# A change to a kernel

A Trainium2 kernel in raw Bass. Each change is traced through the code before it is run; then its result is given, and at the end why.

## The inputs

From the reference program:

~~~python
D_MODEL = 1024
BATCH = 1
SEQ = 256
DEPTH = 2
DEC_BATCH = 8
DEC_SEQ = 8
PAST_LEN = 2048
PAGE_SIZE = 128
MIX_WIDTH = D_MODEL
A_WIDTH = MIX_WIDTH // 2
B_WIDTH = MIX_WIDTH - A_WIDTH
CHUNK_A = 128
A_HEADS = 4
A_HEAD_DIM = A_WIDTH // A_HEADS
B_EXPAND = 128
B_HEADS = B_WIDTH // B_EXPAND
B_DK = B_EXPAND
B_DV = B_WIDTH // B_HEADS
B_QK = B_HEADS * B_DK
CHUNK_B = 64
IN_COLS = 2 * A_WIDTH + 2 * B_QK + 2 * B_WIDTH
SPLITS = [A_WIDTH, 2 * A_WIDTH, 2 * A_WIDTH + B_QK, 2 * A_WIDTH + 2 * B_QK, 2 * A_WIDTH + 2 * B_QK + B_WIDTH]
D_FF = 2816
N_EXPERTS = 8
TOP_K = 2
N_DENSE = (DEPTH + 1) // 2
N_MOE = DEPTH // 2
ALPHA = (2.0 * DEPTH) ** 0.25
BETA = (8.0 * DEPTH) ** -0.25
LN_EPS = 1e-5
RMS_EPS = 1e-6
kernel_name = "hymba_gmlp_hgrn2_deepnorm_adaln_moe_step"
_drawn_inputs = setup_inputs
def setup_inputs(seed: int = 0) -> dict:
    key = jax.random.key(seed)
    ks = jax.random.split(key, 32)
    def nrm(k, shape, scale):
        return jax.random.normal(k, shape, jnp.float32) * scale
    d = D_MODEL
    gate_offset = jnp.concatenate([jnp.zeros((2 * d,), jnp.float32), jnp.ones((d,), jnp.float32),
                                   jnp.zeros((2 * d,), jnp.float32), jnp.ones((d,), jnp.float32)])
    return {
        'x_prompt': nrm(ks[0], (BATCH, SEQ, d), 1.0),
        'x_sample': nrm(ks[1], (DEC_BATCH, DEC_SEQ, d), 1.0),
        'state_hgrn': nrm(ks[2], (DEPTH, DEC_BATCH, B_HEADS, B_DK, B_DV), 0.5),
        'c_prompt': nrm(ks[3], (BATCH, d), 1.0),
        'c_sample': nrm(ks[4], (DEC_BATCH, d), 1.0),
        'w_ada': nrm(ks[5], (DEPTH, d, 6 * d), 0.2 * d ** -0.5),
        'b_ada': nrm(ks[6], (DEPTH, 6 * d), 0.02) + gate_offset,
        'w_in': nrm(ks[7], (DEPTH, d, IN_COLS), d ** -0.5),
        'w_out': nrm(ks[8], (DEPTH, MIX_WIDTH, d), BETA * MIX_WIDTH ** -0.5),
        'a_ln_w': 1.0 + nrm(ks[9], (DEPTH, A_WIDTH), 0.02),
        'a_ln_b': nrm(ks[10], (DEPTH, A_WIDTH), 0.02),
        'a_ws': nrm(ks[11], (DEPTH, A_HEADS, CHUNK_A, CHUNK_A), CHUNK_A ** -0.5),
        'a_bs': 1.0 + nrm(ks[12], (DEPTH, A_HEADS, CHUNK_A), 0.02),
        'lb_logits': nrm(ks[13], (DEPTH, B_QK), 0.5),
        'b_norm_w': 1.0 + nrm(ks[14], (DEPTH, B_DV), 0.02),
        'ln1_w': 1.0 + nrm(ks[15], (DEPTH, d), 0.02),
        'ln1_b': nrm(ks[16], (DEPTH, d), 0.02),
        'ln2_w': 1.0 + nrm(ks[17], (DEPTH, d), 0.02),
        'ln2_b': nrm(ks[18], (DEPTH, d), 0.02),
        'w_ff_gate': nrm(ks[19], (N_DENSE, d, D_FF), d ** -0.5),
        'w_ff_up': nrm(ks[20], (N_DENSE, d, D_FF), d ** -0.5),
        'w_ff_down': nrm(ks[21], (N_DENSE, D_FF, d), BETA * D_FF ** -0.5),
        'w_router': nrm(ks[22], (N_MOE, d, N_EXPERTS), d ** -0.5),
        'e_gate': nrm(ks[23], (N_MOE, N_EXPERTS, d, D_FF), d ** -0.5),
        'e_up': nrm(ks[24], (N_MOE, N_EXPERTS, d, D_FF), d ** -0.5),
        'e_down': nrm(ks[25], (N_MOE, N_EXPERTS, D_FF, d), BETA * D_FF ** -0.5),
    }
def setup_inputs(seed=0):
    import zlib
    import numpy as np
    out = dict(_drawn_inputs(seed))
    spreads = {}
    factors = {'a_ln_w': 8.018, 'a_ln_b': 8.204, 'a_bs': 4.836, 'b_norm_w': 6.038}
    for name, (base, spread) in spreads.items():
        noise = np.random.default_rng([zlib.crc32(name.encode()), seed]).standard_normal(out[name].shape)
        drawn = base * np.exp(spread * noise) if base else spread * noise
        out[name] = __import__('jax').numpy.asarray(drawn.astype(out[name].dtype))
    for name, factor in factors.items():
        out[name] = (out[name] * factor).astype(out[name].dtype)
    return out
~~~

## The kernel

This version passes the check below. Parts that the changes do not touch are left out, as marked.

~~~python
from contextlib import ExitStack
import concourse.bass as bass
from concourse import mybir
ALU = mybir.AluOpType
ACT = mybir.ActivationFunctionType
AX = mybir.AxisListType
F32 = mybir.dt.float32
F32R = mybir.dt.float32r
I32 = mybir.dt.int32
P = 128
class Signal:
    def __init__(self, sem, per=1, base=0):
        self.sem, self.per, self.base = sem, per, base
    def at(self, turn, i=0):
        return turn * self.per + (self.base + i + 1)
def hybrid_trunk(nc, x_prompt, x_sample, state_hgrn, c_prompt, c_sample, w_ada, b_ada, w_in, w_out,
# ... lines 17 to 19 left out
    D = x_prompt.shape[2]
    TP = x_prompt.shape[1]
    NB, DS = x_sample.shape[0], x_sample.shape[1]
    TS = NB * DS
    T = TP + TS
    DEPTH = w_ada.shape[0]
    KD = D // P
# ... lines 27 to 29 left out
    DFF = w_ff_gate.shape[2]
    ALPHA = (2.0 * DEPTH) ** 0.25
    LN_EPS, RMS_EPS = 1e-5, 1e-6
    NM = 6 * KD
    NC = 1 + NB
# ... lines 35 to 40 left out
    CW = 256
    SLOT = KD * CW
    NFC = DFF // CW
# ... lines 44 to 48 left out
    NADA = 6 * D // CW
# ... lines 50 to 79 left out
    NALL = DEPTH * NADA
# ... lines 81 to 87 left out
    LATE = 6
    NEARLY = NALL - 2 * LATE
# ... lines 90 to 121 left out
    with ExitStack() as ctx:
        def sb(name, shape, dt=F32, c=ctx):
            return c.enter_context(nc.sbuf_tensor(name, shape, dt))
        def signal(name, per=1, base=0):
            return Signal(ctx.enter_context(nc.semaphore(name)), per, base)
# ... lines 127 to 129 left out
        xT = sb("xT", [P, KD, T])
        ident = sb("ident", [P, P])
        ones = sb("ones", [P, P])
        col_iota = sb("col_iota", [P, P])
        rep8 = sb("rep8", [DS, TS])
        same_seq = sb("same_seq", [TS, TS])
# ... lines 136 to 142 stand in the diff
        lbv = sb("lbv", [P, DEPTH, 2, H])
        lnA = sb("lnA", [P, DEPTH, 4 * KD])
# ... lines 145 to 148 left out
        nmean = wide[:, 0:T]
# ... lines 150 to 157 left out
        with ExitStack() as c1:
# ... lines 159 to 166 left out
            S = sb("S", [P, H, T], c=c1)
# ... lines 168 to 186 left out
            ms, rs = vmv, vstat
        with ExitStack() as c2:
# ... lines 189 to 191 left out
            with ExitStack() as cx:
                sb("lnx_pad", [P, (NT * NE * P - 4 * T)], c=cx)
                lnx = sb("lnx", [P, 4, T], c=cx)
# ... lines 195 to 207 left out
            before = sb("before", [P, P], c=c2)
# ... lines 209 to 219 left out
        with ExitStack() as c3:
            xtok = sb("xtok", [P, NT, D], c=c3)
            crow = sb("crow", [NC, D], c=c3)
# ... lines 223 to 225 left out
        with ExitStack() as c5:
            xg0 = [sb("xg0_hi", [P, KD, 2 * P], F32R, c=c5), sb("xg0_lo", [P, KD, 2 * P], F32R, c=c5)]
            aT_hi = sb("aT_hi", [P, 4, P], F32R, c=c5)
# ... lines 229 to 235 stand in the diff
        prep_in = signal("prep_in")
        consts = signal("consts")
# ... lines 238 to 305 left out
        sh_mm = signal("sh_mm", 2)
        sh_ready = signal("sh_ready", 2)
# ... lines 308 to 319 stand in the diff
        g_mm = signal("g_mm", 2)
        g_read = signal("g_read", 2)
# ... lines 322 to 366 left out
        f_rs = signal("f_rs")
# ... lines 368 to 373 stand in the diff
        def chunk_source(kind, l, c):
            if kind == "ada":
# ... lines 376 to 385 left out
        def slot_as(slot, kind):
            if kind == "down":
                return slot.rearrange("p (j n) -> p j n", n=D)
            return slot.rearrange("p (k n) -> p k n", n=2 * CW if kind == "ada" else CW)
# ... lines 390 to 451 left out
        def _(pool):
            count = [0]
            def link(ins):
                count[0] += 1
                ins.then_inc(pool_link.sem, 1)
                pool.wait_ge(pool_link.sem, count[0])
# ... lines 458 to 479 left out
            link(pool.affine_select(out=in_seq[:], in_=ones[0:TS, 0:NB], compare_op=ALU.is_ge, fill=0.0, base=0,
# ... lines 481 to 483 left out
            link(pool.tensor_tensor(in_half[:], in_seq[:, 0:NB // 2], in_seq[:, NB // 2:NB], ALU.add))
# ... lines 485 to 487 left out
            link(pool.affine_select(out=lower_e[:], in_=ones[:, 0:NE * NE].rearrange("p (i j) -> p i j", j=NE),
# ... lines 489 to 500 stand in the diff
                                       ALU.subtract).then_inc(less_mean.sem, 1)
            for l in range(DEPTH):
# ... lines 503 to 519 left out
                if l == 0:
                    pool.wait_ge(ada_used.sem, NEARLY)
# ... lines 522 to 557 left out
            for i, n in enumerate(POOL_OUT):
# ... lines 559 to 562 left out
                pool.tensor_tensor(xtok[0:nt, t, cols], xtok[0:nt, t, cols], ln_rows[0:nt, 1, cols], ALU.add).then_inc(out_done[n].sem, 1)
# ... lines 564 to 585 left out
        def ada_wide(p):
            return wide[:] if p < NEARLY // 2 else accT[:].rearrange("p k t -> p (k t)")[:, 0:2 * CW]
# ... lines 588 to 595 left out
        def sum_banks(i):
            return (bank[1], bank[2]) if i else (bank[7], bank[6])
        @block.tensor
        def _(pe):
            def split_mm(out, xh, xl, wh, wl, start, stop, w_moves=False):
# ... lines 601 to 603 left out
                    return pe.matmul(out, xl, wh, start=False, stop=stop)
                pe.matmul(out, wh, xh, start=start, stop=False)
# ... lines 606 to 612 stand in the diff
                if half == 0 and before_it:
# ... lines 614 to 627 stand in the diff
                pe.wait_ge(ada_row.sem, p + 1)
                for m in range(4):
                    last = pe.transpose(bank[ada_bank(p)][:, m * P:(m + 1) * P], ada_wide(p)[:, m * P:(m + 1) * P], ident[:])
                last.then_inc(ada_T.sem, 1)
                adas[0] += 1
            def ada_group(l, w, m):
                for i in group_ada.get((w, m), []) if l == 0 else []:
                    ada(i)
# ... lines 636 to 643 left out
            def win_first(l):
                parts_ = [(split_chunk(("win", l, WIN_ORDER[w])), w, m) for w in range(2) for m in range(2)]
                for kk in range(KD):
                    if kk % 2 == 0:
                        pe.wait_ge(h_lo.sem, h_lo.at(l, kk // 2))
                    for (wh, wl), w, m in parts_:
                        cols = slice(m * P, (m + 1) * P)
                        last = split_mm(bank[1 + 2 * w + m][:, 0:T], act_hi[:, kk, :], act_lo[:, kk, :],
                                        wh[:, kk, cols], wl[:, kk, cols], kk == 0, kk == KD - 1)
# ... lines 653 to 658 stand in the diff
                n_proj[0] += 4
            def win(l, w):
                wh, wl = split_chunk(("win", l, WIN_ORDER[w]))
                tok = WIN_ORDER[w] // 2 in (1, 4)
                for m in range(NT if tok else 2):
                    pe.wait_ge(proj_read.sem, n_proj[0] - 1)
                    b = proj_bank(n_proj[0])
                    for kk in range(KD):
# ... lines 667 to 670 left out
                        else:
                            cols = slice(m * P, (m + 1) * P)
# ... lines 673 to 677 left out
                    if (l, w, m) == (0, NWIN - 1, 0):
                        ada_turn()
# ... lines 680 to 689 left out
                                         start=True, stop=True)
                last.then_inc(lvl_done.sem, 1)
# ... lines 692 to 707 stand in the diff
                    pe.wait_ge(x_in.sem, 16 * 2)
                if n >= 2:
# ... lines 710 to 721 left out
            for i in range(ADA_A):
                ada(i)
# ... lines 724 to 732 left out
            for l in range(DEPTH):
                for w in range(NWIN):
# ... lines 735 to 738 left out
                    if w == 2:
                        pe.wait_ge(prep_in.sem, 16 * 4 * (l + 1))
                        if l:
                            pe.wait_ge(ada_sum.sem, NALL // 2)
# ... lines 743 to 756 left out
                for t, t0, n in VTILES:
# ... lines 758 to 760 left out
                    bias = bsr[:] if t < 2 else bsr[:, :, 0:DS].unsqueeze(2).to_broadcast([1, H, NB, DS])
# ... lines 762 to 844 left out
                shift(l, 0)
                for j in range(2, KD):
# ... lines 847 to 861 stand in the diff
                        if kk % 2 == 0:
                            pe.wait_ge(h_lo.sem, h_lo.at(0, 4 + kk // 2))
                        for n, ((wh, wl), b, done) in enumerate(first):
                            cols = slice(n % 2 * P, (n % 2 + 1) * P)
                            last = split_mm(bank[b][:, 0:T], act_hi[:, kk, :], act_lo[:, kk, :], wh[:, kk, cols], wl[:, kk, cols],
# ... lines 867 to 872 stand in the diff
                        if kind == "down":
                            pe.wait_ge(a_lo.sem, a_lo.at(c))
                            for m in range(KD):
                                i = KD * c + m
                                if KD * (NFC - 2) <= i - 3:
                                    pe.wait_ge(d_read.sem, i - 2 - KD * (NFC - 2))
# ... lines 879 to 883 left out
                                                    j == 0, j == 1)
# ... lines 885 to 892 stand in the diff
                            pe.wait_ge(read.sem, read.at(c - 1, m))
                            for kk in range(KD):
                                last = split_mm(bank[b0 + m][:, 0:T], act_hi[:, kk, :], act_lo[:, kk, :],
# ... lines 896 to 905 stand in the diff
                if i >= 4:
# ... lines 907 to 986 left out
            def turn(rd, e, b):
# ... lines 988 to 1103 left out
        def _(act):
            links = [0]
            def link(ins):
                links[0] += 1
                ins.then_inc(act_link.sem, 1)
                act.wait_ge(act_link.sem, links[0])
            done = [0]
            def make_hi(upto):
                while done[0] <= min(upto, NSPLIT - 1):
# ... lines 1113 to 1116 left out
                    act.activation(w_hi[:, i % SPL, :], slot, ACT.Copy).then_inc(hi_ready.sem, 1)
                    done[0] += 1
            def ada_rows(i):
                p, half = divmod(i, 2)
                if half == 0:
                    return
                act.wait_ge(ada_used.sem, i + 1)
                if p:
                    act.wait_ge(ada_T.sem, p)
                act.activation(ada_wide(p), bank[ada_bank(p)][:, :], ACT.Copy).then_inc(ada_row.sem, 1)
            def squares(l, i, m):
                if m == 0:
                    act.wait_ge(sh_mm.sem, sh_mm.at(l, i))
                    act.activation(lnx[:, 2, :], sum_banks(i)[0][:, 0:T], ACT.Copy, scale=1.0 / P).then_inc(sh_ready.sem, 1)
                    act.activation(warm[:], eps[:, 0:1], ACT.Sqrt)
                act.wait_ge(dev_ready.sem, dev_ready.at(l, KD * i + m))
                if m >= 2:
# ... lines 1134 to 1145 stand in the diff
                act.activation(tok_hi[:, t, 512 * half:512 * half + 512], bank[1 + i % 4][:, :], ACT.Copy).then_inc(h2_hi.sem, 1)
            def modulated(l, i, out):
                sh, sc = 3 * KD * i, 3 * KD * i + KD
                for a in range(4):
                    if (l, i) == (0, 0):
                        act.wait_ge(mod_read.sem, mod_read.at(0, 0))
                    else:
                        act.wait_ge(xn_ready.sem, xn_ready.at(l if i else l - 1, 4 * (1 - i) + a))
# ... lines 1154 to 1158 left out
                    for kk in (2 * a, 2 * a + 1):
                        last = act.activation(out[:, kk, 0:TP], xT[:, kk, 0:TP], ACT.Identity, scale=modT[:, sc + kk, 0:1],
                                              bias=modT[:, sh + kk, 0:1])
                    last.then_inc(hp_ready.sem, 1)
                    if (l, i) != (DEPTH - 1, 1):
                        ks = slice(2 * a, 2 * a + 2)
                        act.wait_ge(hp_ready.sem, hp_ready.at(l, 4 * i + a))
                        act.wait_ge(hs_ready.sem, hs_ready.at(l, 4 * i + a))
                        act.activation(act_hi[:, ks, :], out[:, ks, :], ACT.Copy).then_inc(h_hi.sem, 1)
# ... lines 1168 to 1171 left out
            def expert_hi(rd, first, upto):
                for i in range(first, min(upto, NR - 1) + 1):
# ... lines 1174 to 1177 left out
                    act.activation(w_hi[:, (NSPLIT + i) % SPL, :], raw[:, s, :], ACT.Copy).then_inc(hi_ready.sem, 1)
            act.wait_ge(crow_in.sem, 16 * 2)
            act.activation(crow[:], crow[:], ACT.Silu).then_inc(crow_silu.sem, 1)
            for i in range(6):
                ada_rows(i)
            act.wait_ge(vec_ready.sem, 1)
            act.activation(lt[:, 2:4, :], lt[:, 0:2, :], ACT.Exp).then_inc(lt_exp.sem, 1)
            ada_rows(6)
            ada_rows(7)
            make_hi(0)
            evs = [0]
# ... lines 1189 to 1196 stand in the diff
                    what, half = WIN_ORDER[w] // 2, WIN_ORDER[w] % 2
                    for i in [j for kk in range(KD) for j in group_ada.get((0, kk), [])] if (l, w) == (0, 0) else []:
                        ada_rows(i)
                    for m in range(NT if what in (1, 4) else 2):
# ... lines 1201 to 1203 left out
                        if what in (1, 4):
                            t0, n = TILES[m]
                            dst = (vtok if what == 1 else itok)[0:n, m, half * CW:(half + 1) * CW]
                            src, func = b[0:n, 0:CW], ACT.Gelu if what == 1 else ACT.Copy
# ... lines 1208 to 1213 left out
                        for i in group_ada.get((w, m), []) if l == 0 and w > 1 else []:
                            ada_rows(i)
# ... lines 1216 to 1218 left out
                    if w == 2:
                        act.wait_ge(ws_T.sem, ws_T.at(l, 0))
                        act.activation(wsT[:].rearrange("p h t -> p (h t)"), bank[7][:, :], ACT.Copy).then_inc(ws_read.sem, 1)
# ... lines 1222 to 1232 left out
                    if w == 9:
                        act.wait_ge(v_var.sem, v_var.at(l))
                        act.activation(vmv[:, :, 2], vmv[:, :, 1], ACT.Sqrt, bias=eps[:, 0:1]).then_inc(v_sd.sem, 1)
                act.wait_ge(D_ready.sem, D_ready.at(l, NL - 1))
                act.activation(D_[:], D_[:], ACT.Exp).then_inc(E_ready.sem, 1)
                for t, t0, n in VTILES:
                    act.wait_ge(kd_T.sem, kd_T.at(l, t))
                    act.activation(kd[0:n, t, :], bank[3 + t][0:n, :], ACT.Copy).then_inc(kd_ready.sem, 1)
                act.wait_ge(sp_mm.sem, sp_mm.at(l, 0))
                act.activation(kdsp[:, NT * AW:SLOT], bank[6][:, :], ACT.Copy).then_inc(sp_ready.sem, 1)
                act.wait_ge(mx_read.sem, mx_read.at(l, 2))
                act.activation(act_hi[:, 0:H, :], ug[:, 0:H, :], ACT.Copy).then_inc(mix_hi.sem, 1)
                base = split_index[("wout", l, 0)]
                def squared(t):
                    n = VTILES[t][2]
                    act.wait_ge(*((ot_mm.sem, ot_mm.at(l, t)) if t < 2 else (qs_mm.sem, qs_mm.at(l, H - 1))))
                    act.activation(osq[0:n, t % 2, :], bank[(1, 2, 5)[t]][0:n, :], ACT.Square).then_inc(osq_ready.sem, 1)
                def root(i):
# ... lines 1251 to 1253 left out
                    act.activation(ms[0:n, ts, :], ms[0:n, ts, :], ACT.Sqrt, scale=1.0 / P, bias=eps[0:n, 1:2]).then_inc(osd_ready.sem, 1)
                def mixed(t):
                    _, t0, n = VTILES[t]
                    act.wait_ge(ob_ready.sem, ob_ready.at(l, t))
                    act.activation(act_hi[:, H:2 * H, t0:t0 + n], ug[:, H:2 * H, t0:t0 + n], ACT.Copy).then_inc(mix_hi.sem, 1)
                def keep_state(h):
                    act.wait_ge(qs_mm.sem, qs_mm.at(l, h))
                    for b in range(NB):
                        c0 = TP + (b + 1) * DS - 1
                        last = act.activation(states[h][:, b, :], states[h][:, b, :], ACT.Copy, scale=fe[:, h, c0:c0 + 1])
# ... lines 1264 to 1279 left out
                        if j in (2, 4, 6):
                            keep_state(j // 2)
# ... lines 1282 to 1293 stand in the diff
                    for c in range(NFC):
                        for m in range(2):
# ... lines 1296 to 1299 left out
                        make_hi(at[("up", c + 1)] if c < NFC - 1 else at[("down", c)])
# ... lines 1301 to 1303 left out
                        act.activation(dT_hi[c % 2].rearrange("p j t -> p (j t)"), aa[:, :], ACT.Copy).then_inc(a_hi.sem, 1)
                        make_hi(at[("down", c)])
                    make_hi(at[("down", NFC - 1)] + 2)
# ... lines 1307 to 1314 stand in the diff
            act.activation(spread[:, 0:2, 0:P], ident[:].unsqueeze(1).to_broadcast([P, 2, P]), ACT.Copy)
            act.activation(spread[0:TS, 2, P - TS:P], ident[0:TS, 0:TS], ACT.Copy).then_inc(spread_ready.sem, 1)
# ... lines 1317 to 1321 left out
            def gathered(rd, p, f):
                act.wait_ge(gx_mm.sem, gx_mm.at(rd, NF * p + f))
                act.activation(xg_hi[p % 2][:, 2 * f:2 * f + 2, :].rearrange("p k s -> p (k s)"),
                               bank[gather_bank(p, f)][:, :], ACT.Copy).then_inc(xg_hi_ready.sem, 1)
# ... lines 1326 to 1334 left out
            def turned(rd, e, b):
# ... lines 1336 to 1340 left out
                act.activation(aT_hi[:].rearrange("p j s -> p (j s)")[:, 0:w], bank[7][:, 0:w], ACT.Copy).then_inc(ea_hi.sem, 1)
            def weighted(rd, e):
# ... lines 1343 to 1345 left out
                for half in range(2):
                    act.activation(y_hi[:, 512 * half:512 * half + 512], bank[5 + half][:, :], ACT.Copy,
                                   scale=wslot[:, e:e + 1]).then_inc(yw_hi.sem, 1)
            def experts(rd):
# ... lines 1350 to 1356 left out
                for e in range(NE):
# ... lines 1358 to 1370 left out
                    for b in range(1, NEB):
# ... lines 1372 to 1384 left out
                        if b == 2:
# ... lines 1386 to 1390 left out
                            act.activation(GT[:, TP:T], bank[0][:, 2 * MW + P - TS:2 * MW + P], ACT.Copy).then_inc(GT_read.sem, 1)
# ... lines 1392 to 1405 left out
            act.activation(fmv[:, :, 2], fmv[:, :, 1], ACT.Sqrt, bias=eps[:, 0:1]).then_inc(f_sd.sem, 1)
            act.wait_ge(f_rs.sem, 1)
            for n in POOL_OUT:
# ... lines 1409 to 1412 left out
                act.activation(xtok[0:nt, t, cols], xtok[0:nt, t, cols], ACT.Copy, scale=fmv[0:nt, t, 3:4]).then_inc(f_by_rs.sem, 1)
        @block.vector
        def _(dve):
            links = [0]
            def link(ins):
                links[0] += 1
                ins.then_inc(dve_link.sem, 1)
                dve.wait_ge(dve_link.sem, links[0])
            done = [0]
            def make_lo(upto):
                while done[0] <= min(upto, NSPLIT - 1):
                    i = done[0]
                    dve.wait_ge(hi_ready.sem, i + 1)
                    dve.tensor_tensor(w_lo[:, i % SPL, :], raw_slot(landed["w", i][0]),
                                      w_hi[:, i % SPL, :].bitcast(F32), ALU.subtract).then_inc(lo_ready.sem, 1)
                    done[0] += 1
            def expert_lo(rd, first, upto):
                for i in range(first, min(upto, NR - 1) + 1):
                    s, r = moe_raw(i), (NSPLIT + i) % SPL
                    dve.wait_ge(hi_ready.sem, rd * NR + (NSPLIT + i + 1))
                    dve.tensor_tensor(w_lo[:, r, :], raw[:, s, :], w_hi[:, r, :].bitcast(F32),
                                      ALU.subtract).then_inc(lo_ready.sem, 1)
# ... lines 1435 to 1438 left out
            def center(l, i, m):
                if m == 0:
                    dve.wait_ge(sh_ready.sem, sh_ready.at(l, i))
                dve.wait_ge(z_ready.sem, z_ready.at(l, KD * i + m))
                dve.tensor_tensor(xT[:, m, :], xT[:, m, :], lnx[:, 2, :], ALU.subtract).then_inc(dev_ready.sem, 1)
            def quarter(row, a):
                return row.unsqueeze(1).to_broadcast([P, 2, T])
            def minus_mean(l, i, a):
                ks = slice(2 * a, 2 * a + 2)
# ... lines 1448 to 1460 stand in the diff
                    dve.wait_ge(less_mean.sem, less_mean.at(l, 3 * i + a - 1))
                dve.tensor_tensor(xT[:, ks, :], xT[:, ks, :], quarter(nmean[:], a), ALU.mult).then_inc(xn_ready.sem, 1)
                dve.wait_ge(xn_ready.sem, xn_ready.at(l, 4 * i + a))
            def modulate(l, i, out):
                sh, sc = 3 * KD * i, 3 * KD * i + KD
                def low(a):
                    ks = slice(2 * a, 2 * a + 2)
                    dve.wait_ge(h_hi.sem, h_hi.at(l, 4 * i + a))
                    dve.tensor_tensor(act_lo[:, ks, :], out[:, ks, :], act_hi[:, ks, :].bitcast(F32),
                                      ALU.subtract).then_inc(h_lo.sem, 1)
# ... lines 1471 to 1474 left out
                for a in range(4):
                    ks = slice(2 * a, 2 * a + 2)
                    if (l, i) != (0, 0):
                        normalise(l if i else l - 1, 1 - i, a)
                    link(dve.tensor_tensor(samples(out[:, ks, TP:T]), samples(xT[:, ks, TP:T]), per_seq(sc + 2 * a, 2), ALU.mult))
                    dve.tensor_tensor(samples(out[:, ks, TP:T]), samples(out[:, ks, TP:T]), per_seq(sh + 2 * a, 2),
                                      ALU.add).then_inc(hs_ready.sem, 1)
# ... lines 1482 to 1498 left out
            def modulation(l, part):
                a, b = (0, 2 * KD) if part == 0 else (2 * KD, NM)
                dve.wait_ge(ada_sum.sem, l * (NADA // 2) + b * P // (2 * CW))
                bias = vecT[:, l, V_ADA + a:V_ADA + b].unsqueeze(2).to_broadcast([P, b - a, NC])
# ... lines 1503 to 1505 left out
                if (l, part) != (0, 0):
# ... lines 1507 to 1509 left out
                    scale, shift = modT[:, sc:sc + KD, :], modT[:, sc - KD:sc, :]
# ... lines 1511 to 1522 left out
            def ada_sums(p):
                c = p % (NADA // 2)
                dve.wait_ge(ada_T.sem, p + 1)
                dve.tensor_reduce(bank[0][:, 4 * NC * c:4 * NC * (c + 1)].rearrange("p (m c) -> p m c", c=NC),
                                  bank[ada_bank(p)][:, :].rearrange("p (m g c) -> p m c g", m=4, g=4)[:, :, 0:NC, :],
                                  AX.X, ALU.add).then_inc(ada_sum.sem, 1)
# ... lines 1529 to 1561 left out
            for l in range(DEPTH):
# ... lines 1563 to 1578 left out
                for w in range(NWIN):
# ... lines 1580 to 1586 left out
                    if w == 2:
# ... lines 1588 to 1592 left out
                        dve.tensor_scalar(k[:], fe[:], -1.0, 1.0, ALU.mult, ALU.add).then_inc(fg_ready.sem, 1)
# ... lines 1594 to 1610 left out
                    if w >= 4 and w - 4 < NL - 1:
# ... lines 1612 to 1619 left out
                        dve.tensor_tensor(d4[:, :, :, hb:2 * hb], b4[:, :, :, hb:2 * hb], mid, ALU.subtract).then_inc(D_ready.sem, 1)
# ... lines 1621 to 1691 left out
                def scaled(t):
                    n = VTILES[t][2]
                    dve.tensor_tensor(vtok[0:n, t, :].rearrange("p (h v) -> p h v", v=P),
                                      bank[(1, 2, 5)[t]][0:n, :].rearrange("p (h v) -> p h v", v=P),
                                      rs[0:n, t, 0:H].unsqueeze(2).to_broadcast([n, H, P]), ALU.mult).then_inc(on_ready.sem, 1)
# ... lines 1697 to 1702 left out
                def low_b(t):
                    _, t0, n = VTILES[t]
                    dve.wait_ge(mix_hi.sem, mix_hi.at(l, 1 + t))
                    dve.tensor_tensor(act_lo[:, H:2 * H, t0:t0 + n], ug[:, H:2 * H, t0:t0 + n],
                                      act_hi[:, H:2 * H, t0:t0 + n].bitcast(F32), ALU.subtract).then_inc(mix_lo.sem, 1)
# ... lines 1708 to 1720 left out
                dve.tensor_tensor(act_lo[:, 0:H, :], ug[:, 0:H, :], act_hi[:, 0:H, :].bitcast(F32),
                                  ALU.subtract).then_inc(mix_lo.sem, 1)
# ... lines 1723 to 1729 left out
                for h in range(H):
                    last = dve.scalar_tensor_tensor(stp[:, h, :], stp[:, h, :], fe[:, h, TP - 1:TP], bank[6][:, h * P:(h + 1) * P],
                                                    ALU.mult, ALU.add)
# ... lines 1733 to 1744 left out
                for m in range(KD):
                    if m:
                        make_lo(min(base + m // 2 + 2, base + NWO + 1 if l == 0 else base + NWO - 1))
                    if m in (3, 5, 7):
# ... lines 1749 to 1761 stand in the diff
                deviation(l, 0)
                modulate(l, 1, hf)
                if l == 0:
                    at = {key: split_index[(key[0], 0, key[1])] for key in FFN_ORDER}
                    def gather_down(c):
                        for m in range(KD):
                            i = KD * c + m
                            dve.wait_ge(d_mm.sem, i + 1)
                            if c < NFC - 2:
                                if c:
                                    dve.wait_ge(d_added.sem, d_added.at(c - 1, m))
                                    ins = dve.tensor_tensor(accT[:, m, :], accT[:, m, :], bank[5 + i % 3][:, 0:T], ALU.add)
# ... lines 1774 to 1778 left out
                            last = add_gated(m, bank[5 + i % 3], 5 * KD, (d_read.sem, d_read.at(c - NFC + 2, m)), (d_read.sem, 1))
# ... lines 1780 to 1785 left out
                    def flush():
                        for m in range(KD):
                            dve.wait_ge(d_added.sem, d_added.at(NFC - 3, m))
# ... lines 1789 to 1800 left out
                    def low_part(c):
                        dve.wait_ge(a_hi.sem, a_hi.at(c))
                        dve.tensor_tensor(dT_lo[c % 2].rearrange("p j t -> p (j t)"), aa[:, :],
                                          dT_hi[c % 2].rearrange("p j t -> p (j t)").bitcast(F32), ALU.subtract).then_inc(a_lo.sem, 1)
# ... lines 1805 to 1827 left out
            def tokens_low(i):
# ... lines 1829 to 1832 left out
                dve.tensor_tensor((tok_hi if t == 2 else tok_lo)[r0:P, t, cols], bank[1 + i % 4][r0:P, :],
                                  tok_hi[r0:P, t, cols].bitcast(F32), ALU.subtract).then_inc(h2_lo.sem, 1)
# ... lines 1835 to 1840 left out
            dve.tensor_tensor(lg[:, 1], lg[:, 0], over_e(0), ALU.subtract).then_inc(rt_sub.sem, 1)
# ... lines 1842 to 1863 left out
            dve.tensor_scalar(cnt[:, 9:10], cnt[:, 8:9], P + 0.5, 1.0, ALU.is_gt, ALU.add).then_inc(sc_read.sem, 1)
            link(dve.tensor_scalar(cnt[:, 10:11], cnt[:, 8:9], 2 * P + 0.5, None, ALU.is_gt))
            dve.tensor_tensor(rounds_i[:], cnt[:, 9:10], cnt[:, 10:11], ALU.add).then_inc(rounds_ready.sem, 1)
# ... lines 1867 to 1880 left out
            dve.tensor_tensor(spread[:, :, P + NE:MW], comb, spread[:, :, P:P + NE].bitcast(F32),
                              ALU.subtract).then_inc(spread_ready.sem, 1)
            def gathered(rd, p, f):
                dve.wait_ge(xg_hi_ready.sem, xg_hi_ready.at(rd, NF * p + f))
                ks = slice(2 * f, 2 * f + 2)
                dve.tensor_tensor(xg_lo[p % 2][:, ks, :].rearrange("p k s -> p (k s)"), bank[gather_bank(p, f)][:, :],
                                  xg_hi[p % 2][:, ks, :].rearrange("p k s -> p (k s)").bitcast(F32),
                                  ALU.subtract).then_inc(xg_lo_ready.sem, 1)
# ... lines 1889 to 1898 left out
            def turned(rd, e, b):
                w = EB[b][1]
                dve.wait_ge(ea_hi.sem, ea_hi.at(rd, NEB * e + b))
                dve.tensor_tensor(aT_lo[:].rearrange("p j s -> p (j s)")[:, 0:w], bank[7][:, 0:w],
                                  aT_hi[:].rearrange("p j s -> p (j s)")[:, 0:w].bitcast(F32), ALU.subtract).then_inc(ea_lo.sem, 1)
            def weighted(rd, e):
                for half in range(2):
                    cols = slice(512 * half, 512 * half + 512)
                    dve.wait_ge(yw_hi.sem, yw_hi.at(rd, 2 * e + half))
                    dve.scalar_tensor_tensor(y_lo[:, cols], bank[5 + half][:, :], wslot[:, e:e + 1], y_hi[:, cols].bitcast(F32),
                                             ALU.mult, ALU.subtract).then_inc(yw_lo.sem, 1)
            def scattered(rd, e, m):
# ... lines 1911 to 1914 left out
                elif e:
                    dve.wait_ge(sc_read.sem, sc_read.at(rd, KD * (e - 1) + m))
                    dve.tensor_tensor(accT[:, m, :], accT[:, m, :], b[:, 0:T], ALU.add).then_inc(sc_read.sem, 1)
# ... lines 1918 to 2061 left out
~~~

## The check

Each version is built for the chip and then run in the instruction-level simulator with its race detector on. The run must end, and the outputs must be finite and agree with the reference within bounds. A version can fail by a data race, a semaphore race, a deadlock, NaN or inf, wrong values, a read of memory that it has not written, or a refusal by the build. The simulator fills memory that was never written with NaN and refuses most reads of bytes that still belong to an earlier tile.

## Change 1, to the kernel above

~~~diff
--- before.py
+++ after.py
@@ -136,7 +136,7 @@
         in_seq = sb("in_seq", [TS, NB])
         in_half = sb("in_half", [TS, NB // 2])
         lower_e = sb("lower_e", [P, NE, NE])
-        eps = sb("eps", [P, 2])
+        eps = sb("eps", [P, 3])
         cT = sb("cT", [P, KD, 32])
         NV = NM + 4 * KD + H + 1
         vecT = sb("vecT", [P, DEPTH, NV])
@@ -229,7 +229,8 @@
             aT_lo = sb("aT_lo", [P, 4, P], F32R, c=c5)
             GT = sb("GT", [P, T], F32R, c=c5)
         xg_hi, xg_lo = ([a[i] for a in (xg0, xg1)] for i in range(2))
-        bank = [ctx.enter_context(nc.psum_tensor(f"bank{i}", [P, 512], F32)) for i in range(8)]
+        banks = ctx.enter_context(nc.psum_tensor("bank", [P, 8, 512], F32))
+        bank = [banks[:, i, :] for i in range(8)]
         rows_in = signal("rows_in")
         crow_in = signal("crow_in")
         x_in = signal("x_in")
@@ -308,12 +309,10 @@
         dev_ready = signal("dev_ready", 2 * KD)
         sq_ready = signal("sq_ready", 2 * KD)
         sq_used = signal("sq_used", 2 * KD)
-        sum_mm = signal("sum_mm", 2)
-        md_ready = signal("md_ready", 2)
+        stat_mm = signal("stat_mm", 2 * 3)
+        stat_act = signal("stat_act", 2 * 5)
+        stat_dve = signal("stat_dve", 2 * 2)
         less_mean = signal("less_mean", 2 * 3)
-        msq_ready = signal("msq_ready", 2)
-        var_ready = signal("var_ready", 2)
-        sd_ready = signal("sd_ready", 2)
         xn_ready = signal("xn_ready", 8)
         y_ready = signal("y_ready")
         x_ready = signal("x_ready", 2)
@@ -368,6 +367,11 @@
         f_by_rs = signal("f_by_rs")
         out_done = [signal(f"out_done{i}") for i in range(2 * NT)]
         outs = signal("outs")
+        TQ = T // 4
+        LN_SUM = 1.0 / (32.0 * D)
+        QUARTER_SUMS, MEAN_SUMS, ROOT_ROWS = range(3)
+        SUMS_COPIED, MEAN_SQUARED, MEAN_COPIED, ROOTED, ROOT_COPIED = range(5)
+        VARIANCE, INVERSE = range(2)
         block = ctx.enter_context(nc.Block())
         def tiled(ap):
             return ap.rearrange("(k p) n -> p k n", p=P)
@@ -489,12 +493,13 @@
                                     compare_op=ALU.is_ge, fill=0.0, base=-1, pattern=[[1, NE], [-1, NE]],
                                     channel_multiplier=0))
             link(pool.memset(eps[:, 0:1], LN_EPS))
+            link(pool.memset(eps[:, 2:3], 32.0 * 32.0 * LN_EPS))
             pool.memset(eps[:, 1:2], RMS_EPS).then_inc(consts.sem, 1)
             def minus_mean(l, i):
-                pool.wait_ge(md_ready.sem, md_ready.at(l, i))
+                pool.wait_ge(stat_act.sem, stat_act.at(l, 5 * i + MEAN_COPIED))
                 pool.wait_ge(sq_ready.sem, sq_ready.at(l, KD * i + KD - 1))
                 pool.wait_ge(dev_ready.sem, dev_ready.at(l, KD * i + KD - 1))
-                pool.wait_ge(sum_mm.sem, sum_mm.at(l, i))
+                pool.wait_ge(sq_used.sem, sq_used.at(l, KD * i + KD - 1))
                 for a in range(1, 4):
                     ks = slice(2 * a, 2 * a + 2)
                     pool.tensor_tensor(xT[:, ks, :], xT[:, ks, :], lnx[:, 3, :].unsqueeze(1).to_broadcast([P, 2, T]),
@@ -606,7 +611,7 @@
                 pe.matmul(out, wh, xl, start=False, stop=False)
                 return pe.matmul(out, wl, xh, start=False, stop=stop)
             adas = [0]
-            def ada(i):
+            def ada(i, turn=True):
                 w = slot_as(loaded(pe, ("ada", i)), "ada")
                 p, half = divmod(i, 2)
                 before_it = [j for j in range(p) if ada_bank(j) == ada_bank(p)]
@@ -614,14 +619,12 @@
                     pe.wait_ge(ada_sum.sem, before_it[-1] + 1)
                 if half == 0 and p == FREE_7 + 1 - FREE_7 % 2:
                     pe.wait_ge(ws_read.sem, ws_read.at(0, 1))
-                if half == 0 and p == NEARLY // 2 + 1:
-                    pe.wait_ge(var_ready.sem, var_ready.at(0, 0))
                 b = bank[ada_bank(p)]
                 for g in range(4):
                     last = pe.matmul(b[32 * g:32 * g + 32, :], cT[:, 4 * half + g, :], w[:, g, :],
                                      start=(half == 0), stop=(half == 1))
                 last.then_inc(ada_used.sem, 1)
-                if half == 0 and p - adas[0] == 1:
+                if turn and half == 0 and p - adas[0] == 1:
                     ada_turn()
             def ada_turn():
                 p = adas[0]
@@ -653,6 +656,8 @@
                         if kk == KD - 1:
                             last.then_inc(proj.sem, 1)
                     ada_group(l, 0, kk)
+                    if l and kk in (5, 7):
+                        ada_turn()
                 ada_group(l, 1, 0)
                 if l:
                     ada_turn()
@@ -692,16 +697,34 @@
             def shift(l, i):
                 pe.wait_ge(z_ready.sem, z_ready.at(l, KD * i))
                 pe.matmul(sum_banks(i)[0][:, 0:T], ones[:], xT[:, 0, :], start=True, stop=True).then_inc(sh_mm.sem, 1)
-            def sums(l, i, m):
-                a, b = sum_banks(i)
+            def pair_sums(l, i, m):
+                a = sum_banks(i)[0]
                 if m == 0:
                     pe.wait_ge(sh_ready.sem, sh_ready.at(l, i))
-                pe.wait_ge(dev_ready.sem, dev_ready.at(l, KD * i + m))
-                last = pe.matmul(a[:, 0:T], ones[:], xT[:, m, :], start=(m == 0), stop=(m == KD - 1))
-                if m == KD - 1:
-                    last.then_inc(sum_mm.sem, 1)
-                pe.wait_ge(sq_ready.sem, sq_ready.at(l, KD * i + m))
-                pe.matmul(b[:, 0:T], ones[:], lnx[:, m % 2, :], start=(m == 0), stop=(m == KD - 1)).then_inc(sq_used.sem, 1)
+                pe.wait_ge(dev_ready.sem, dev_ready.at(l, KD * i + m + 1))
+                pe.wait_ge(sq_ready.sem, sq_ready.at(l, KD * i + m + 1))
+                first, end = m == 0, m == KD - 2
+                for j in range(2):
+                    pe.matmul(a[32 * j:32 * j + 32, 0:T], ones[:, 0:32], xT[:, m + j, :], start=first, stop=end)
+                for j in range(2):
+                    last = pe.matmul(a[64 + 32 * j:96 + 32 * j, 0:T], ones[:, 0:32], lnx[:, j, :], start=first, stop=end)
+                    last.then_inc(sq_used.sem, 1)
+            def statistics(l, i):
+                a, b = sum_banks(i)
+                pe.wait_ge(stat_act.sem, stat_act.at(l, 5 * i + SUMS_COPIED))
+                for c, rs in ((a, slice(0, 64)), (b, slice(64, 128))):
+                    for j in range(4):
+                        last = pe.matmul(c[32 * j:32 * j + 32, 0:TQ], ones[rs, 0:32], lnx[rs, 0, TQ * j:TQ * (j + 1)],
+                                         start=True, stop=True)
+                last.then_inc(stat_mm.sem, 1)
+                pe.matmul(bank[3][:, 0:T], ones[0:64, :], lnx[0:64, 0, :], start=True, stop=True).then_inc(stat_mm.sem, 1)
+            def spread_root(l, i):
+                pe.wait_ge(stat_dve.sem, stat_dve.at(l, 2 * i + INVERSE))
+                for j in range(4):
+                    js = slice(32 * j, 32 * j + 32)
+                    last = pe.matmul(bank[1 + j][:, 512 - TQ:512], ones[js, :], nmean[js, 0:TQ],
+                                     start=True, stop=True)
+                last.then_inc(stat_mm.sem, 1)
             def turn_x(n):
                 t, t0, nt = VTILES[n // 2]
                 if n == 0:
@@ -847,15 +870,19 @@
                     pe.wait_ge(wo_read.sem, wo_read.at(l, j - 2))
                     half_out(j, 0)
                     half_out(j, 1)
-                    sums(l, 0, j - 2)
+                    if j % 2:
+                        pair_sums(l, 0, j - 3)
                     if j in (2, 4, 6):
                         pe.wait_ge(st_new.sem, st_new.at(l, j // 2 - 1))
                         new_states(j // 2, bank[3:5])
-                sums(l, 0, KD - 2)
-                sums(l, 0, KD - 1)
+                pair_sums(l, 0, KD - 2)
+                statistics(l, 0)
                 if l == 0:
-                    for i in range(NEARLY, NEARLY + LATE):
-                        ada(i)
+                    ada(NEARLY, turn=False)
+                spread_root(l, 0)
+                if l == 0:
+                    for i in range(NEARLY + 1, NEARLY + LATE):
+                        ada(i, turn=False)
                     first = [(split_chunk((kind, 0, 0)), b0 + m, done) for kind, b0, done in (("gate", 1, g_mm), ("up", 3, u_mm))
                              for m in range(2)]
                     for kk in range(KD):
@@ -867,6 +894,8 @@
                                             kk == 0, kk == KD - 1)
                             if kk == KD - 1:
                                 last.then_inc(done.sem, 1)
+                        if kk in (5, 7):
+                            ada_turn()
                     ada_turn()
                     for kind, c in FFN_ORDER[2:]:
                         wh, wl = split_chunk((kind, 0, c))
@@ -885,8 +914,8 @@
                                 last.then_inc(d_mm.sem, 1)
                                 if c == NFC - 1 and m == 2:
                                     shift(l, 1)
-                                if c == NFC - 1 and m >= 4:
-                                    sums(l, 1, m - 4)
+                                if c == NFC - 1 and m == 6:
+                                    pair_sums(l, 1, 0)
                             continue
                         done, read, b0 = (g_mm, g_read, 1) if kind == "gate" else (u_mm, a_ready, 3)
                         for m in range(2):
@@ -896,10 +925,13 @@
                                                 wh[:, kk, m * P:(m + 1) * P], wl[:, kk, m * P:(m + 1) * P],
                                                 kk == 0, kk == KD - 1)
                             last.then_inc(done.sem, 1)
-                    for m in range(KD - 4, KD):
-                        sums(l, 1, m)
-                    for i in range(NEARLY + LATE, NALL):
-                        ada(i)
+                    for m in range(2, KD, 2):
+                        pair_sums(l, 1, m)
+                    statistics(l, 1)
+                    ada(NEARLY + LATE, turn=False)
+                    spread_root(l, 1)
+                    for i in range(NEARLY + LATE + 1, NALL):
+                        ada(i, turn=False)
             rows_of = [[(0, P, 0)], [(0, P, P)], [(0, TS, TP), (TS, P, TP)]]
             def turn_tokens(i):
                 half, t = H2[i]
@@ -1134,12 +1166,17 @@
                     act.wait_ge(sq_used.sem, sq_used.at(l, KD * i + m - 2))
                 act.activation(lnx[:, m % 2, :], xT[:, m, :], ACT.Square).then_inc(sq_ready.sem, 1)
             def deviation(l, i):
-                act.wait_ge(sum_mm.sem, sum_mm.at(l, i))
-                a = sum_banks(i)[0][:, 0:T]
-                act.activation(lnx[:, 3, :], a, ACT.Copy, scale=1.0 / D).then_inc(md_ready.sem, 1)
-                act.activation(lnx[:, 2, :], a, ACT.Square, scale=1.0 / D).then_inc(msq_ready.sem, 1)
-                act.wait_ge(var_ready.sem, var_ready.at(l, i))
-                act.activation(nmean[:], nmean[:], ACT.Sqrt, bias=eps[:, 0:1]).then_inc(sd_ready.sem, 1)
+                a = sum_banks(i)[0]
+                act.wait_ge(sq_used.sem, sq_used.at(l, KD * i + KD - 1))
+                act.activation(lnx[:, 0, :], a[:, 0:T], ACT.Copy).then_inc(stat_act.sem, 1)
+                act.wait_ge(stat_mm.sem, stat_mm.at(l, 3 * i + QUARTER_SUMS))
+                act.activation(lnx[:, 2, 0:TQ], a[:, 0:TQ], ACT.Square, scale=LN_SUM).then_inc(stat_act.sem, 1)
+                act.wait_ge(stat_mm.sem, stat_mm.at(l, 3 * i + MEAN_SUMS))
+                act.activation(lnx[:, 3, :], bank[3][:, 0:T], ACT.Copy, scale=LN_SUM).then_inc(stat_act.sem, 1)
+                act.wait_ge(stat_dve.sem, stat_dve.at(l, 2 * i + VARIANCE))
+                act.activation(nmean[:, 0:TQ], nmean[:, 0:TQ], ACT.Sqrt, scale=32.0 * 32.0, bias=eps[:, 2:3]).then_inc(stat_act.sem, 1)
+                act.wait_ge(stat_mm.sem, stat_mm.at(l, 3 * i + ROOT_ROWS))
+                act.activation(nmean.rearrange("p (j t) -> p j t", j=4), banks[:, 1:5, 512 - TQ:512], ACT.Copy).then_inc(stat_act.sem, 1)
             def tokens_high(i):
                 half, t = H2[i]
                 act.wait_ge(h2_T.sem, i + 1)
@@ -1189,8 +1226,8 @@
             for l in range(DEPTH):
                 modulated(l, 0, hmix)
                 if l:
-                    ada_rows(NALL - 2)
-                    ada_rows(NALL - 1)
+                    for i in range(NEARLY + LATE, NALL):
+                        ada_rows(i)
                 base = split_index[("win", l, WIN_ORDER[0])]
                 for w in range(NWIN):
                     make_hi(min(base + w + 2, base + NWIN - 1))
@@ -1282,12 +1319,9 @@
                 squares(l, 0, KD - 2)
                 squares(l, 0, KD - 1)
                 deviation(l, 0)
-                if l == 0:
-                    for i in range(NEARLY, NEARLY + 4):
-                        ada_rows(i)
                 modulated(l, 1, hf)
                 if l == 0:
-                    for i in range(NEARLY + 4, NEARLY + LATE):
+                    for i in range(NEARLY, NEARLY + LATE):
                         ada_rows(i)
                     at = {key: split_index[(key[0], 0, key[1])] for key in FFN_ORDER}
                     make_hi(at[("gate", 1)])
@@ -1307,8 +1341,6 @@
                     for m in range(KD):
                         squares(l, 1, m)
                     deviation(l, 1)
-                    for i in range(NEARLY + LATE, NALL - 2):
-                        ada_rows(i)
             act.wait_ge(rt_mm.sem, 1)
             act.activation(lgT[:], bank[5][0:NE, 0:T], ACT.Copy).then_inc(rt_row.sem, 1)
             tokens_high(2)
@@ -1448,13 +1480,15 @@
                 link(dve.tensor_tensor(xT[:, ks, :], xT[:, ks, :], quarter(lnx[:, 3, :], a), ALU.subtract))
             def deviation(l, i):
                 dve.wait_ge(dev_ready.sem, dev_ready.at(l, KD * i + KD - 1))
-                dve.wait_ge(msq_ready.sem, msq_ready.at(l, i))
-                dve.wait_ge(sq_used.sem, sq_used.at(l, KD * i + KD - 1))
-                dve.scalar_tensor_tensor(nmean[:], sum_banks(i)[1][:, 0:T], 1.0 / D, lnx[:, 2, :], ALU.mult,
-                                         ALU.subtract).then_inc(var_ready.sem, 1)
+                dve.wait_ge(stat_act.sem, stat_act.at(l, 5 * i + MEAN_SQUARED))
+                dve.wait_ge(stat_mm.sem, stat_mm.at(l, 3 * i + QUARTER_SUMS))
+                dve.scalar_tensor_tensor(nmean[:, 0:TQ], sum_banks(i)[1][:, 0:TQ], LN_SUM, lnx[:, 2, 0:TQ], ALU.mult,
+                                         ALU.subtract).then_inc(stat_dve.sem, 1)
+                dve.wait_ge(stat_act.sem, stat_act.at(l, 5 * i + MEAN_COPIED))
                 minus_mean(l, i, 0)
-                dve.wait_ge(sd_ready.sem, sd_ready.at(l, i))
-                link(dve.reciprocal(nmean[:], nmean[:]))
+                dve.wait_ge(stat_act.sem, stat_act.at(l, 5 * i + ROOTED))
+                dve.reciprocal(nmean[:, 0:TQ], nmean[:, 0:TQ]).then_inc(stat_dve.sem, 1)
+                dve.wait_ge(stat_act.sem, stat_act.at(l, 5 * i + ROOT_COPIED))
             def normalise(l, i, a):
                 ks = slice(2 * a, 2 * a + 2)
                 if a:
@@ -1749,13 +1783,15 @@
                         renew(m // 2, bank[3:5])
                         if m == 3:
                             expand(3)
+                    if m >= 2:
+                        center(l, 0, m - 1)
                     dve.wait_ge(wo_mm.sem, wo_mm.at(l, m))
                     add_gated(m, bank[1 + m % 2], gt, (wo_read.sem, wo_read.at(l, m)), (wo_read.sem, 1)).then_inc(z_ready.sem, 1)
                     if m == 0:
                         renew(0, bank[3:5])
                         expand(2)
-                    else:
-                        center(l, 0, m - 1)
+                    if m == 1:
+                        center(l, 0, 0)
                     if m == 1 and l == 0:
                         modulation(1, 0)
                 center(l, 0, KD - 1)
~~~

### Trace

**1. Hunks, in order.**
- `eps` grows to `[P, 3]`.
- Eight PSUM tensors become one `[P, 8, 512]` tensor; `bank[i]` are slices.
- Five signals go; `stat_mm` (6 per layer), `stat_act` (10) and `stat_dve` (4) arrive.
- New constants `TQ = 320 // 4 = 80`, `LN_SUM = 1/(32·1024)`.
- Pool: a memset of `eps[:, 2:3]`; `minus_mean` waits on MEAN_COPIED and `sq_used`.
- PE `ada` gets `turn`; the `var_ready` wait at `p == NEARLY // 2 + 1` goes.
- `win_first` gets two more `ada_turn` calls for `l = 1`.
- `sums` becomes `pair_sums`, `statistics` and `spread_root` (banks a, b, 3, 1 to 4).
- Mixer tail and FFN tail: the new calls; late `ada` calls no longer turn; `ada_turn` at `kk` 5 and 7.
- ACT `deviation` is rewritten; the late `ada_rows` calls move behind `modulated`.
- DVE `deviation` is rewritten; `center` moves ahead of the `wo_mm` wait.

**2. Counts.** NADA = 24, NALL = 48, NEARLY = 36, so the late pairs are p = 18 to 20 and 21 to 23. Old first group: turns inside `ada(38)` and `ada(40)`, plus the final one, three in all. New: `kk` 5, `kk` 7 and the final one, also three. The second group has the same three inside `win_first`. `pair_sums` gives two `sq_used` increments per call and four calls give 8, matching `KD` for each `i`, half of the `2 * KD` per layer. `stat_act` gets five increments per `deviation`; `stat_mm` gets two from `statistics` and one from `spread_root`; `stat_dve` gets two. These agree with the index offsets. The `l = 1, i = 1` round has no printed PE call, and no printed wait uses it.

**3. Values.** Quadrants 0 and 1 of `a` hold the even and odd block sums of the deviation, quadrants 2 and 3 those of the squares. Summing partitions 0 to 63 with ones gives 32 times the total, so `LN_SUM` yields the mean. Quadrant j of `a[:, 0:80]` holds token quarter j. Sqrt with scale 1024 and bias 1024·eps gives 32·sd, the reciprocal gives 1/(32·sd), and the 32-row sum in `spread_root` restores 1/sd. The arithmetic is consistent.

**4. Written-bits in `pair_sums`.** Does a second `start=True` wipe an open group? The Trainium skill, PSUM — Partial Sum Buffer, states that the clear covers only the quadrants the matmul writes. Each group has its own quadrant and starts once at `m == 0`. The earlier `shift` output is protected by the `sh_ready` wait.

**5. The two `lnx` square slots.** `pair_sums(m)` needs squares m and m+1, which sit in slots 0 and 1. `squares(m + 2)` waits `sq_used.at(m)`, raised by the slot 0 matmul, and `squares(m + 3)` waits for the slot 1 matmul. First trip: j = 3 runs `pair_sums(0)`, needing `dev_ready` 1. DVE issues `center(1)` at m = 2 before `wait wo_mm(2)`, needing only `z_ready` 1. Last in-loop trip: j = 7, `pair_sums(4)` needs `center(5)`, issued at m = 6. `pair_sums(6)` needs `center(6)` at m = 7 and the trailing `center(7)`. The PE and DVE orders leave no cycle; the placement of ACT's squares 0 to 5 is left out.

**6. Row tiles in `statistics`.** The four matmuls into `a` all take `ones[0:64]`, so they share a row tile and differ in column tile. The matmuls with `rs = 64:128` write `b`, another bank. The MEAN_SUMS matmul uses rows 0 to 63 and writes bank 3. `spread_root` has four row tiles and four banks, `bank[1 + j]`. The same skill page forbids different row tiles on one bank at once; none of these groups shares one. Operand start partitions are 0, 32, 64 or 96, matching for both operands.

**7. Bank a and `lnx[:, 0]`.** The ACT copy waits for the eighth `sq_used`, raised by the last matmul. The Trainium skill, TensorE, states matmuls finish in program order, so all four groups are complete and slot 0 is no longer read. PE overwrites `a` only after SUMS_COPIED. ACT's write of `lnx[:, 2, 0:80]` follows the last `center` through `dev_ready`, then the square, then `sq_used`. Ordered.

**8. Bank 3 at MEAN_SUMS.** For i = 0, DVE's last `renew(3, bank[3:5])` precedes `center(6)` and `center(7)` in the queue, and PE waits for `dev_ready` 7. The body of `renew` is left out, so its completion signals cannot be quoted. For i = 1 the up-projection readers precede the `a_lo` wait of the last down chunk.

**9. `spread_root` writes.** PE waits INVERSE. DVE's reciprocal follows waits on MEAN_COPIED and ROOTED, and ROOTED follows VARIANCE. So ACT's reads of `a` and bank 3, and DVE's read of `b`, are complete; this matters for i = 1, where `a` and `b` are banks 1 and 2. For i = 0, DVE's reads of banks 1 and 2 in `add_gated` precede `z_ready`, which `center` waits on. ACT rewrites `nmean` after ROOT_ROWS, when PE has read it. DVE waits ROOT_COPIED before `normalise`.

**10. Banks 1 to 4 after `spread_root`.** ACT reads columns 432 to 511. The next PE writers are the gate/up matmuls and `win_first`, behind `h_lo`, which follows `normalise` and ROOT_COPIED. The `ada` calls issued straight after `spread_root` write whole banks with no such wait, so safety needs `ada_bank(p)` outside 1 to 4. Its definition is left out.

**11. The removed wait.** `ada(38)`, p = 19, used to wait `var_ready(0, 0)`, the end of DVE's read of bank 6. It now follows `spread_root(0, 0)`, whose INVERSE wait implies VARIANCE. Covered. `ada(36)` is issued right after `statistics`, while ACT and DVE still read banks 7, 6 and 3. In the passing code it ran unguarded while banks 7 and 6 were read, so p = 18 uses neither. It also accumulates into its bank across the gate matmuls. With banks 1 to 4 written by gate/up before `ada_rows(37)` now runs, three late pairs must sit in banks 5, 6 and 7; a ring 5, 6, 7 fits the removed wait at p = 19.

**12. Three pairs open, no turn.** `ada(p)` waits `ada_sum` of the previous pair on its bank. On that ring, p = 18 to 20 need earlier pairs, none after 17, already summed. p = 21 (`ada(42)`) needs pair 18 and lands on bank 5 after the down reads, which `dev_ready` 7 covers. With only two late banks, `ada(40)` would wait for a turn issued later and hang; the lines deciding this are left out.

**13. Turns against ACT order.** ACT runs `modulated` fully, then `ada_rows`. PE's turn at `kk = 5` waits `ada_row` 19, and all `h_hi` increments precede that copy. For p = 19 the copy waits `ada_T` 19, given at `kk = 5`. For `l = 1`, `modulated(1, 0)` needs the layer 1 shift and scale from pairs 12 to 15, early ones. `ada_wide` for late pairs is `accT`, not `wide`, so `nmean` is untouched.

**14. Weighing.** No printed line gives a certain fault. The riskiest new access is PE's write into banks 1 to 4 in `spread_root` and ACT's four-bank read, closed by the INVERSE wait, the ROOT_ROWS wait and `dve.wait_ge(... ROOT_COPIED)`. The remaining exposure lies in left-out lines: `ada_bank`, `renew` and the weight ring. The forecast is a pass, with a bank race or a hang as the alternatives.

Verdict before the run: it passes the check (chance of passing: 62 in 100).

### Result

The version passed the check.

## Why change 1 passed

A near version failed with a data race:

~~~text
PsumBankConflict: PSUM bank conflict (core 0): PE WRITE(bank7) and the earlier PE WRITE(bank7) both use PSUM bank 7, partitions 0-31, and nothing orders them: the earlier instruction is PE instruction #1323 and engine PE is only synchronized with PE instructions through #1322. PSUM collision: two Tensor Engine matmuls from different row tiles (stationary operands at SBUF partitions 0 and 64, tiling mode 64x32) write the same PSUM bank quadrant (partitions 0-31 and 0-31) without ordering. The PE array runs different row tiles of one tiling mode concurrently; on trn2 this is NRT error 1004 (PSUM_COLLISION) at 4 or more fp32 columns per matmul and silently wrong sums at 1-2 columns.
[cut]
~~~

From that version to this one (the hunks that bear on the fault; 3 others are left out):

~~~diff
--- before.py
+++ after.py
@@ -230,5 +230,6 @@
             GT = sb("GT", [P, T], F32R, c=c5)
         xg_hi, xg_lo = ([a[i] for a in (xg0, xg1)] for i in range(2))
-        bank = [ctx.enter_context(nc.psum_tensor(f"bank{i}", [P, 512], F32)) for i in range(8)]
+        banks = ctx.enter_context(nc.psum_tensor("bank", [P, 8, 512], F32))
+        bank = [banks[:, i, :] for i in range(8)]
         rows_in = signal("rows_in")
         crow_in = signal("crow_in")
@@ -714,16 +713,15 @@
                 a, b = sum_banks(i)
                 pe.wait_ge(stat_act.sem, stat_act.at(l, 5 * i + SUMS_COPIED))
-                for r in range(2):
-                    rs = slice(64 * r, 64 * r + 64)
+                for c, rs in ((a, slice(0, 64)), (b, slice(64, 128))):
                     for j in range(4):
-                        last = pe.matmul(a[32 * j:32 * j + 32, TQ * r:TQ * (r + 1)], ones[rs, 0:32], lnx[rs, 0, TQ * j:TQ * (j + 1)],
+                        last = pe.matmul(c[32 * j:32 * j + 32, 0:TQ], ones[rs, 0:32], lnx[rs, 0, TQ * j:TQ * (j + 1)],
                                          start=True, stop=True)
                 last.then_inc(stat_mm.sem, 1)
-                pe.matmul(b[:, 0:T], ones[0:64, :], lnx[0:64, 0, :], start=True, stop=True).then_inc(stat_mm.sem, 1)
+                pe.matmul(bank[3][:, 0:T], ones[0:64, :], lnx[0:64, 0, :], start=True, stop=True).then_inc(stat_mm.sem, 1)
             def spread_root(l, i):
                 pe.wait_ge(stat_dve.sem, stat_dve.at(l, 2 * i + INVERSE))
                 for j in range(4):
                     js = slice(32 * j, 32 * j + 32)
-                    last = pe.matmul(sum_banks(i)[0][:, 512 - T + TQ * j:512 - T + TQ * (j + 1)], ones[js, :], nmean[js, 0:TQ],
+                    last = pe.matmul(bank[1 + j][:, 512 - TQ:512], ones[js, :], nmean[js, 0:TQ],
                                      start=True, stop=True)
                 last.then_inc(stat_mm.sem, 1)
@@ -1169,5 +1167,5 @@
                 act.activation(lnx[:, m % 2, :], xT[:, m, :], ACT.Square).then_inc(sq_ready.sem, 1)
             def deviation(l, i):
-                a, b = sum_banks(i)
+                a = sum_banks(i)[0]
                 act.wait_ge(sq_used.sem, sq_used.at(l, KD * i + KD - 1))
                 act.activation(lnx[:, 0, :], a[:, 0:T], ACT.Copy).then_inc(stat_act.sem, 1)
~~~

The tightest place is `statistics`, where one PE stream issues matmuls from two row tiles with no wait between them. The Trainium skill, PSUM — Partial Sum Buffer, states that different row tiles must not write one bank at once, and that software must keep them apart. The message gives the same rule.

The near version looped `for r in range(2)` and wrote both halves into `a`, at columns `TQ * r:TQ * (r + 1)`. For i = 0, `a` is `bank[7]`. The stationary operands `ones[0:64, 0:32]` and `ones[64:128, 0:32]` match the message's partitions 0 and 64 and its 64x32 mode, and j = 0 gives partitions 0-31. The message names no source line, so #1323 is likely the first j = 0 matmul. Disjoint columns did not separate them.

This version keeps it right with `for c, rs in ((a, slice(0, 64)), (b, slice(64, 128)))`, which gives each row tile its own bank. The rows 0-63 mean sum moves from `b` to `bank[3]`, away from the rows 64-127 writes. `spread_root` puts its four row tiles on `bank[1 + j]`. The near version wrote them all into `a`, likely a second collision, which the printed part of the message does not report. The pass covers the simulator only.

On a chip. No chip run of this version is shown, and a pass in the simulator leaves that open.

The trace in hindsight. The forecast was right, and step 6 decided it. It checked the row tiles in `statistics` and `spread_root` against their banks, and `statistics` is where the near version failed.

Step 11 has one false sentence, that p = 18 accumulates "across the gate matmuls". `ada(37)`, which closes that group, is issued before the gate loop, so the group stays open only across `spread_root(0, 0)`. What lasts into the gate matmuls is the finished sum, which waits in its bank for `ada_rows(37)`.

Step 10's list of next PE writers is incomplete. After `spread_root(1, 0)` neither the gate/up matmuls nor `win_first` follows. `tokens_high` reads `bank[1 + i % 4]`, so the token turns write banks 1 to 4 there, and their waits are left out.

Steps 8 (`renew`), 10 to 12 (`ada_bank`) and part of 5 (ACT's squares) rested on left-out lines. The ring 5, 6, 7 in step 11 was an inference, and it remains unconfirmed. Its premise that p = 18 ran unguarded ignores the `ada_sum` wait and any wait inside `loaded`, whose body is left out.

For this run, the pass settles three doubts. The late `ada` calls showed no bank race against the ROOT_COPIED read. Three open pairs caused no hang. Bank 3 showed no conflict.

To carry over. When a change splits a PE sum into matmuls whose operands start at different SBUF partitions, list the row tile and output bank of each back-to-back matmul. Different row tiles of one tiling mode need different banks or quadrants, a wait or an explicit drain, because disjoint columns of one bank quadrant still collide.
